# A change to a kernel

A Trainium2 kernel in raw Bass. Each change is traced through the code before it is run; then its result is given, and at the end why.

## The inputs

From the reference program:

~~~python
D_MODEL = 1024
BATCH = 1
SEQ = 256
DEPTH = 1
HEAD_DIM = 64
MOBA_HEADS = 4
MOBA_BLOCK = 256
MOBA_TOPK = 3
MOBA_Q_CHUNK = 32
FOX_HEADS = 4
ATTN_Q_BLOCK = 128
CONV_CH = 256
CONV_K = 31
MLA_HEADS = 4
MLA_Q_LORA = 256
MLA_KV_LORA = 128
MLA_NOPE = 64
MLA_ROPE = 32
MLA_V = 64
ROPE_THETA = 10000.0
BRANCH_W = 256
N_BRANCH = 4
N_GROUPS = 4
EXPERTS_PER_GROUP = 8
N_EXPERTS = N_GROUPS * EXPERTS_PER_GROUP
TOPK_IN_GROUP = 2
EXPERT_FF = 256
MOE_ROW_BLOCK = 128
NORM_EPS = 1e-6
NEG_INF = -1e30
MOBA_W = MOBA_HEADS * HEAD_DIM
FOX_W = FOX_HEADS * HEAD_DIM
IN_COLS = 3 * MOBA_W + 3 * FOX_W + FOX_HEADS + 2 * CONV_CH + MLA_Q_LORA + MLA_KV_LORA + MLA_ROPE
kernel_name = "hybrid_moba_fox_conv_mla_hmoe"
_drawn_inputs = setup_inputs
def setup_inputs(seed: int = 0) -> dict:
    key = jax.random.key(seed)
    ks = jax.random.split(key, 26)
    f32 = jnp.float32
    nrm = lambda k, shape, sc: jax.random.normal(k, shape, f32) * sc
    L = DEPTH
    return {
        "x": nrm(ks[0], (BATCH, SEQ, D_MODEL), 1.0),
        "norm1_g": 1.0 + nrm(ks[1], (L, D_MODEL), 0.02),
        "w_in": nrm(ks[2], (L, D_MODEL, IN_COLS), D_MODEL ** -0.5),
        "b_forget": 4.0 + nrm(ks[3], (L, FOX_HEADS), 0.5),
        "conv_w": nrm(ks[4], (L, CONV_K, CONV_CH), CONV_K ** -0.5),
        "conv_b": nrm(ks[5], (L, CONV_CH), 0.02),
        "conv_ln_g": 1.0 + nrm(ks[6], (L, CONV_CH), 0.02),
        "conv_ln_b": nrm(ks[7], (L, CONV_CH), 0.02),
        "mla_gq": 1.0 + nrm(ks[8], (L, MLA_Q_LORA), 0.02),
        "mla_wuq": nrm(ks[9], (L, MLA_Q_LORA, MLA_HEADS * (MLA_NOPE + MLA_ROPE)), MLA_Q_LORA ** -0.5),
        "mla_gkv": 1.0 + nrm(ks[10], (L, MLA_KV_LORA), 0.02),
        "mla_wukv": nrm(ks[11], (L, MLA_KV_LORA, MLA_HEADS * (MLA_NOPE + MLA_V)), MLA_KV_LORA ** -0.5),
        "w_gate": nrm(ks[12], (L, N_BRANCH, D_MODEL, D_MODEL), D_MODEL ** -0.5),
        "b_gate": nrm(ks[13], (L, N_BRANCH, D_MODEL), 0.02),
        "w_branch": nrm(ks[14], (L, N_BRANCH, BRANCH_W, D_MODEL), BRANCH_W ** -0.5),
        "w_out": nrm(ks[15], (L, D_MODEL, D_MODEL), D_MODEL ** -0.5),
        "norm2_g": 1.0 + nrm(ks[16], (L, D_MODEL), 0.02),
        "w_router_group": nrm(ks[17], (L, D_MODEL, N_GROUPS), D_MODEL ** -0.5),
        "b_router_group": nrm(ks[18], (L, N_GROUPS), 0.01),
        "w_router_expert": nrm(ks[19], (L, D_MODEL, N_EXPERTS), D_MODEL ** -0.5),
        "b_router_expert": nrm(ks[20], (L, N_EXPERTS), 0.01),
        "w_exp_gate": nrm(ks[21], (L, N_EXPERTS, D_MODEL, EXPERT_FF), D_MODEL ** -0.5),
        "w_exp_up": nrm(ks[22], (L, N_EXPERTS, D_MODEL, EXPERT_FF), D_MODEL ** -0.5),
        "w_exp_down": nrm(ks[23], (L, N_EXPERTS, EXPERT_FF, D_MODEL), EXPERT_FF ** -0.5),
        "final_g": 1.0 + nrm(ks[24], (D_MODEL,), 0.02),
    }
def setup_inputs(seed=0):
    import zlib
    import numpy as np
    out = dict(_drawn_inputs(seed))
    spreads = {}
    factors = {'conv_ln_b': 15.98,
     'mla_gq': 3.167,
     'mla_gkv': 4.641,
     'b_gate': 3.142,
     'b_router_group': 14.304,
     'b_router_expert': 27.202,
     'final_g': 23.252,
     'b_forget': 24.696,
     'conv_b': 5.073,
     'conv_ln_g': 8.0,
     'norm2_g': 4.47}
    for name, (base, spread) in spreads.items():
        noise = np.random.default_rng([zlib.crc32(name.encode()), seed]).standard_normal(out[name].shape)
        drawn = base * np.exp(spread * noise) if base else spread * noise
        out[name] = __import__('jax').numpy.asarray(drawn.astype(out[name].dtype))
    for name, factor in factors.items():
        out[name] = (out[name] * factor).astype(out[name].dtype)
    return out
~~~

## The kernel

This version passes the check below. Parts that the changes do not touch are left out, as marked.

~~~python
from contextlib import ExitStack
import numpy as np
import concourse.bass as bass
from concourse import mybir
F32 = mybir.dt.float32
F32R = mybir.dt.float32r
I32 = mybir.dt.int32
ALU = mybir.AluOpType
ACT = mybir.ActivationFunctionType
AXX = mybir.AxisListType.X
P = 128
D = 1024
T = 256
TT = T // P
KD = D // P
# ... lines 16 to 29 left out
STEP_FROM = (0, 4, 16, 8, 12, 24)
STEPS = len(STEP_FROM)
GROUPS = 2 * STEPS
# ... lines 33 to 45 left out
PARTW = 4 * 260
NPART = 4
# ... lines 48 to 69 left out
for _n, _c in (("ident", P), ("tri", 256), ("iota", STEP_SLOTS), ("down", EG),
# ... lines 71 to 75 left out
def shape_tables():
# ... lines 77 to 95 left out
    put("down", np.arange(EG) - 100)
    return t
def after(engine, semaphore, value):
    if not isinstance(value, int) or value > 0:
        engine.wait_ge(semaphore, value)
def trunk_kernel(nc, A, out):
    ctx = ExitStack()
    with ctx:
# ... lines 104 to 108 left out
        def alias(name, of, at, n, dt):
            return nc.alloc_sbuf_tensor_at(name, [P, n], dt, offset=placed[of] + 4 * at)[:, :]
        names = """params_in ident_in tables_in norm_in wmla_in bias_in router_in
# ... lines 112 to 121 left out
            rank_ps total_ps counts_sb sel_ready gather_ps xe_ready key_ready columns_ps places_ready rows_ps order_ready over_ready
            wselt_ps selt_sb hid_ps gate_ps hid_t hid_ready hidt_ps hidt_sb y_ps y_hi y_split o_ps
# ... lines 124 to 135 left out
        def area(at, n):
            return EX[:, mixer_area + at:mixer_area + at + n]
# ... lines 138 to 157 left out
        def carver(area_ap, size):
            used = [0]
            def carve(n, start=None):
                if start is not None:
# ... lines 162 to 215 left out
        HTTV = mo(512)
        HTT = HTTV.rearrange("p (a j c) -> p a j c", a=2, j=2)
# ... lines 218 to 281 left out
        HGB = vv(32)
        kept = carver(PAR[:, 2:NROWS], NROWS - 2)
        POS, KEPT_OG, KEPT_OE1, KEPT_OE2 = kept(NE), kept(TT * NG), kept(TT * EG), kept(TT * EG)
        CNT = HGB
        UNITS_OF = BR[:, 0:1 + MAX_UNITS]
        gap = (EXTRA_AT - MISC_AT) // 2
        LIST = alias("expert_list", "w_parts", MISC_AT, gap, I32)
        dd = carver(alias("destinations", "w_parts", MISC_AT + gap, gap, F32), gap)
        WGT = dd(4).rearrange("p (c t) -> p c t", c=2)
        DEST = dd(4).rearrange("p (c t) -> p c t", c=2)
        OVER = dd(4).rearrange("p (c t) -> p c t", c=2)
        AT = dd(4 * STEPS).rearrange("p (n c t) -> p n c t", c=2, t=TT)
        def rope_row(head):
            return 64 * (head % 2) + 32 * (head // 2)
        def par(name, i=0):
            c = ROWS[name] + i
            return PAR[:, c:c + 1]
        bank = [ctx.enter_context(nc.psum_tensor(f"bank{i}", [P, 512], F32)) for i in range(8)]
        PA, PB, BRB, S0, S1, PT, PV, MISC = bank
        OUT = (S0, S1, PT, PV)
        HT = (PA, PB, BRB, MISC)
# ... lines 303 to 309 stand in the diff
        out_v = out[0].rearrange("(t p) d -> p t d", p=P)
        w_in_v = A["w_in"][0].rearrange("(p k) n -> p k n", k=KD)
        w_out_v = A["w_out"][0].rearrange("(m p) n -> p m n", p=P)
        e_gate = A["w_exp_gate"][0].rearrange("e (p k) f -> e p (k f)", k=KD)
        e_up = A["w_exp_up"][0].rearrange("e (p k) f -> e p (k f)", k=KD)
        e_down = A["w_exp_down"][0].rearrange("e (p j) d -> e p (j d)", j=2)
        def unit_dma(n):
            raw = RAW[n % NRAW]
            if n < NIN:
                _, a, b = W_IN_UNITS[n]
                return raw[:, 0:8 * (b - a)].rearrange("p (k n) -> p k n", k=8), w_in_v[:, :, a:b]
            if n < NIN + NGATE:
                g = n - NIN
                i, u = BRANCHES[g // 4], g % 4
                cols = slice(u * 256, u * 256 + 256)
                return (raw[:, 0:2048].rearrange("p (k n) -> p k n", k=8),
                        A["w_gate"][0, i].rearrange("(p k) n -> p k n", k=8)[:, :, cols])
            u = n - NIN - NGATE
            return raw[:, 0:2048].rearrange("p (m n) -> p m n", m=2), w_out_v[:, 2 * u:2 * u + 2, :]
        def branch_dma(g):
            i, u = BRANCHES[g // 4], g % 4
# ... lines 331 to 334 left out
        def part(w, q, cols=slice(0, 1024)):
            at = (q % NPART) * PARTW
            return w[:, at + cols.start:at + cols.stop]
# ... lines 338 to 353 left out
        def part_slice(w, q, where):
            a, b, k = where
            if k is None:
                return part(w, q, slice(a, b))
            return part(w, q).rearrange("p (k n) -> p k n", k=k)[:, :, a:b]
        def tiles(n, pair):
            at = STEP_FROM[n]
            if at < WIDE:
                return [(at + 2 * pair + e, CAP_WIDE * e, CAP_WIDE) for e in range(2)]
            return [(at + 4 * pair + e, CAP_NARROW * e, CAP_NARROW) for e in range(4)]
        LOADS = []
        for g in range(GROUPS):
            for position, _, _ in tiles(g // 2, g % 2):
                LOADS += [(position, 0, g), (position, 1, g)]
            if g not in (0, GROUPS - 2):
                for early in range(g - 1 if g in (1, GROUPS - 1) else g, g + 1):
                    LOADS += [(position, 2, early) for position, _, _ in tiles(early // 2, early % 2)]
        LOAD_OF = {(position, kind): i for i, (position, kind, _) in enumerate(LOADS)}
        FIRST_SORTED = min(i for i, (position, _, _) in enumerate(LOADS) if position >= STATIC)
        LAST = len(LOADS)
        HALVED = range(LAST - 4, LAST)
        def given_back(i):
            _, kind, g = LOADS[i - RING]
            return (min(LOAD_OF[position, 0] for position, _, _ in tiles(g // 2, g % 2)), kind) if kind < 2 else (i - RING, kind)
        ISSUE = sorted(range(RING, LAST), key=given_back)
        def landed(i):
            return 16 * (i // RING + 1)
        def ring_loads(r):
            return len(range(r, len(LOADS), RING))
        def wide(pair, k):
# ... lines 384 to 391 stand in the diff
        ranks_read = {}
        block = ctx.enter_context(nc.Block())
        def f32(ap):
            return ap.bitcast(F32)
        def stripes(ap):
            return ap.rearrange("p (q k) -> p k q", k=KD)
        def by_k(ap):
            return ap.rearrange("p (k q) -> p k q", k=KD)
        @block.sync
        def _(sp):
            for t in range(TT):
                sp.dma_start(H[:, t, :], x_v[:, t, :]).then_inc(x_tile_in[t], 16)
            def load_unit(n):
                if n >= NRAW:
                    sp.wait_ge(s.w_lo, 2 * (n - NRAW) + 2)
                dst, src = unit_dma(n)
                if n:
                    sp.dma_start(dst, src).then_inc(raw_in[n % NRAW], 16)
                else:
                    sp.dma_start(dst[:, :, 0:P], src[:, :, 0:P]).then_inc(s.first_half, 16)
                    sp.dma_start(dst[:, :, P:2 * P], src[:, :, P:2 * P]).then_inc(raw_in[n % NRAW], 16)
# ... lines 413 to 475 left out
            def freed(i):
# ... lines 477 to 479 left out
                elif kind == 1:
# ... lines 481 to 551 left out
        def _(act):
# ... lines 553 to 565 left out
            def split_hi(q):
# ... lines 567 to 574 left out
                for where, raw in part_copies(q):
                    ins = nc.scalar.activation(part_slice(WH, q, where), raw, ACT.Copy)
# ... lines 577 to 579 left out
            for b in range(4):
                act.wait_ge(s.xt_ps, b + 1)
                for k in (2 * b, 2 * b + 1):
                    nc.scalar.activation(XH[:, k * T:(k + 1) * T], bank[4 + b][:, (k % 2) * T:(k % 2 + 1) * T], ACT.Copy,
# ... lines 584 to 596 left out
            def attend(p):
                b, hp = PAIRS[p]
                for h in range(2):
# ... lines 600 to 602 left out
                    nc.scalar.activation((PTS, PTS2)[h], (PT, MISC)[h][:, 0:384], ACT.Copy).then_inc(s.pt_sb, 1)
                act.wait_ge(s.pv_ps, 2 * p + 2)
                nc.scalar.activation(YT[b][:, hp, :], PV[:, 0:T], ACT.Copy).then_inc(s.attn_ready, 1)
            def projection(n):
# ... lines 607 to 610 left out
                if kind.endswith("q"):
                    nc.scalar.activation(flat(Q[b]), pb[:, :], ACT.Copy).then_inc(s.proj_evac, 1)
                else:
                    act.wait_ge(s.zeros_ready, 2)
                    for h in range(HEADS):
                        r = slice(64 * (h % 2), 64 * (h % 2) + 64)
                        ins = nc.scalar.activation(KB[b][r, h, :], pb[r, (h // 2) * T:(h // 2 + 1) * T], ACT.Copy)
                    ins.then_inc(s.proj_evac, 1)
            def merged_hi(m):
                act.wait_ge(s.merged, NGATE - 8 + m // 2 + 1)
                for i in (m, m + 1):
                    nc.scalar.activation(MH[:, i * T:(i + 1) * T], M[:, i * T:(i + 1) * T], ACT.Copy, scale=0.5)\
                        .then_inc(s.merge_hi, 1)
            def branch_x_hi(i):
# ... lines 625 to 633 left out
                nc.scalar.activation(BXH, YT[b], ACT.Copy).then_inc(s.branch_x_hi, 1)
            def branch_w_hi(g):
# ... lines 636 to 640 left out
                nc.scalar.activation(BWH[g % 2], BRAW[g % NRAW].rearrange("p (j n) -> p j n", j=2), ACT.Copy)\
                    .then_inc(s.branch_w_hi, 1)
            split_hi(1)
            for n in range(NIN + NGATE + 1):
# ... lines 645 to 657 left out
                if n == 1:
                    act.wait_ge(s.part_done, 2)
                    nc.scalar.activation(flat(CQ), PA[:, :], ACT.Copy)
                    nc.scalar.activation(TMPA, PA[:, :], ACT.Square).then_inc(s.cq_step, 1)
                if n == 2:
                    act.wait_ge(s.part_done, 4)
                    nc.scalar.activation(CKV, PB[:, 0:T], ACT.Copy)
# ... lines 665 to 676 left out
                if n == 6:
                    act.wait_ge(s.part_done, 12)
                    act.wait_ge(s.kpe_ps, 1)
                    nc.scalar.activation(TMPB, PB[:, :], ACT.Copy).then_inc(s.conv_a_sb, 1)
# ... lines 681 to 684 left out
                if n == 10:
                    act.wait_ge(s.part_done, 20)
                    nc.scalar.activation(VM[:, 0, :], PB[:, 0:T], ACT.Copy)
                    nc.scalar.activation(VM[:, 1, :], MISC[:, 0:T], ACT.Copy).then_inc(s.proj_evac, 1)
# ... lines 689 to 713 left out
            for t in range(TT):
# ... lines 715 to 720 left out
                def residual_hi():
                    act.wait_ge(s.h_rstd, t + 1)
                    nc.scalar.activation(by_k(XH[:, t * D:(t + 1) * D]), stripes(H[:, t, :]), ACT.Copy, scale=RS[:, t:t + 1])\
                        .then_inc(s.hs_hi, 1)
                residual_root()
                residual_hi()
                if t == 0:
                    for quarter in range(3):
                        act.wait_ge(s.hst_ps, quarter + 1)
                        nc.scalar.activation(M[:, quarter * 512:(quarter + 1) * 512], HT[quarter][:, :], ACT.Copy).then_inc(s.hst_sb_act, 1)
            act.wait_ge(s.total_ps, 1)
            nc.scalar.activation(CNT, S0[:, 0:NE], ACT.Copy).then_inc(s.counts_sb, 1)
            act.wait_ge(s.router_exp, 1)
            nc.scalar.activation(RB[:, 8:16], RB[:, 0:8], ACT.Exp).then_inc(s.router_exp, 1)
            act.wait_ge(s.router_exp, 3)
            nc.scalar.activation(RB[:, 18:20], RB[:, 16:18], ACT.Exp).then_inc(s.router_exp, 1)
            def tanh_gate(n, pair):
                after(act, s.hid_ps, n * 2 + pair + 1)
                if not (isinstance(n, int) and n == 0):
                    after(act, s.hid_ready, n * 2 + pair)
                nc.scalar.activation(TH[:, pair, :], hidden_bank(n, pair)[:, 0:FF], ACT.Tanh, scale=0.5).then_inc(s.hid_t, 1)
# ... lines 742 to 748 stand in the diff
                for k in (2 * b, 2 * b + 1):
                    nc.scalar.activation(M[:, k * T:(k + 1) * T], src[:, (k % 2) * T:(k % 2 + 1) * T], ACT.Copy,
                                         scale=G2[:, k:k + 1]).then_inc(s.xe_ready, 1)
            def step(n, gathering=False):
                tanh_gate(n, 0)
                y_high(n, 0, 0)
# ... lines 755 to 776 stand in the diff
                take_gathered(0, b, bank[b])
            first_step()
            for n in range(1, STEPS - 1):
                step(n, True)
            count = act.value_load(LIST[0:1, NE:NE + 1], min_val=0, max_val=MAX_OVER)
            n = STEPS - 1
            tanh_gate(n, 0)
            act.wait_ge(s.final_g_ps, 1)
            for half in range(2):
                nc.scalar.activation(FG[:, half * 512:half * 512 + 512], (STEP_Y, SPARE)[half][:, :], ACT.Copy)\
                    .then_inc(s.final_g_ready, 1)
            tanh_gate(n, 1)
            act.wait_ge(s.warm, 2)
            warm_roots()
            y_high(n, 0, 0)
            y_high(n, 0, 1)
            act.wait_ge(s.y_ps, n * 4 + 3)
            nc.scalar.activation(LAST_Y[:, 0, :], HIDDEN[:, :], ACT.Copy, scale=WS[:, 1:2]).then_inc(s.y_hi, 1)
            def square(t, half, total):
                return nc.scalar.activation(SQUARES[2 * half + t], ACC[2 * t + half][:, :], ACT.Square, accum_out=total[:, t:t + 1])
            act.wait_ge(s.half_added, 1)
            square(0, 0, SS).then_inc(s.final_sq, 1)
            act.wait_ge(s.y_ps, n * 4 + 4)
            nc.scalar.activation(LAST_Y2[:, 0:T], STEP_Y[:, 0:T], ACT.Copy, scale=WS[:, 1:2]).then_inc(s.y_hi, 1)
            act.wait_ge(s.half_added, 2)
            square(1, 0, SS).then_inc(s.final_sq, 1)
            with act.If(count > 0):
                with act.Fori(0, count) as j:
                    for b in range(4):
                        take_gathered(j + STEPS, b, gather_bank(STEPS, b))
                    step(j + STEPS)
                act.wait_ge(s.o_ps, count * 4 + 2 * GROUPS)
# ... lines 809 to 817 left out
            for t in range(TT):
                act.wait_ge(s.o_ps, count * 4 + (2 * GROUPS - 1 + t))
# ... lines 820 to 823 left out
            for t in range(TT):
                act.wait_ge(s.final_rstd, t + 1)
                nc.scalar.activation(YOUT[:, t, 0:512], YOUT[:, t, 0:512], ACT.Copy, scale=RS[:, t:t + 1]).then_inc(s.first_half_out, 1)
        @block.vector
        def _(dve):
# ... lines 829 to 865 left out
            def logits(p):
# ... lines 867 to 873 left out
                for h in range(2):
# ... lines 875 to 880 left out
                    elif b == 1:
# ... lines 882 to 924 left out
            for n in range(NIN + NGATE + 1):
# ... lines 926 to 976 left out
                if n == 5:
                    dve.wait_ge(s.kpe_ps, 1)
                    for h in range(HEADS):
                        at = rope_row(h)
                        ins = V.tensor_copy(KPE[at:at + 32, h, :], S1[at:at + 32, 0:T])
# ... lines 982 to 985 left out
                    for h in range(HEADS):
                        at = 64 * (h % 2)
                        r = slice(at, at + HEADS)
                        ins = V.tensor_scalar(CB[r, h, :], MISC[r, T:2 * T], TABS[r, at + h:at + h + 1], -8.0, ALU.mult, ALU.mult)
# ... lines 990 to 1079 left out
            def below(n):
                return tab("down")[:, 0:n]
# ... lines 1082 to 1153 left out
            def order_places():
                dve.wait_ge(s.columns_ps, 1)
                olink(V.tensor_copy(COLS[some, :], STEP_Y[some, 64:66]))
# ... lines 1157 to 1162 left out
            def order_rows():
                dve.wait_ge(s.places_ready, 2)
                dve.wait_ge(s.rows_ps, 1)
                olink(V.tensor_copy(POS, STEP_Y[:, 128:128 + NE]))
                V.tensor_copy(LIST[0:1, 0:NE], STEP_Y[0:1, 96:96 + NE]).then_inc(s.order_ready, 1)
# ... lines 1168 to 1227 left out
                for t in range(TT):
                    V.tensor_tensor(WSEL[:, t, :].rearrange("p (e c) -> p e c", e=QUAD),
                                    f32(SEL[:, t, :]).rearrange("p (e c) -> p e c", e=QUAD),
                                    WT[:, t, n * QUAD:(n + 1) * QUAD].unsqueeze(2).to_broadcast([P, QUAD, CAP_WIDE]), ALU.mult)\
                        .then_inc(s.wsel_ready, 1)
            def place(n, part, place):
                after(dve, s.wselt_ps, n * 2)
                after(dve, s.gather_ps, n * 4)
                slot = tab("iota")[:, 0:STEP_SLOTS]
                for t in range(TT):
                    V.tensor_scalar(SEL[:, t, :], slot, place(0, t), None, ALU.is_equal).then_inc(s.sel_part, 1)
                    V.tensor_scalar(WSEL[:, t, :], slot, place(0, t), WGT[:, 0, t:t + 1], ALU.is_equal, ALU.mult)\
                        .then_inc(s.wsel_part, 1)
                    if t:
                        after(dve, s.wsel_ready, n * 2 + 1)
                    V.tensor_scalar(WSEL2, slot, place(1, t), WGT[:, 1, t:t + 1], ALU.is_equal, ALU.mult).then_inc(s.wsel_part, 1)
                    after(dve, s.sel_part, part * 2 + t + 1)
                    V.scalar_tensor_tensor(SEL[:, t, :], slot, place(1, t), f32(SEL[:, t, :]), ALU.is_equal, ALU.add)\
                        .then_inc(s.sel_chain, 1)
                    after(dve, s.wsel_part, part * 4 + 2 * t + 2)
# ... lines 1248 to 1254 stand in the diff
                after(dve, s.hid_t, n * 2 + pair + 1)
                V.scalar_tensor_tensor(TH[:, pair, :], TH[:, pair, :], 1.0, hidden_bank(n, pair)[:, 0:FF], ALU.add, ALU.mult)\
                    .then_inc(s.step_chain, 1)
                after(dve, s.step_chain, n * 2 + pair + 1)
                V.scalar_tensor_tensor(TH[:, pair, :], TH[:, pair, :], 0.5, hidden_bank(n, pair)[:, FF:2 * FF], ALU.mult, ALU.mult)\
                    .then_inc(s.hid_ready, 1)
            def hidden_t(n, pair):
                after(dve, s.hidt_ps, n * 2 + pair + 1)
                V.tensor_copy(HTT[:, pair, :, :], turned_bank(n, pair)[:, 0:T].rearrange("p (j c) -> p j c", j=2))\
                    .then_inc(s.hidt_sb, 1)
            def slot_weights(n, pair):
                after(dve, s.wselt_ps, n * 2 + pair + 1)
                V.reduce_max(WS[:, pair:pair + 1], TURNED[:, 0:T], AXX).then_inc(s.slot_weight, 1)
                after(dve, s.slot_weight, n * 2 + pair + 1)
                V.tensor_scalar(SELT[:, pair, :], TURNED[:, 0:T], 0.0, None, ALU.is_gt).then_inc(s.selt_sb, 1)
            def step(n, select_next=None):
                hidden(n, 0)
                hidden_t(n, 0)
                slot_weights(n, 1)
                y_low(n, 0, 0)
                y_low(n, 0, 1)
                if select_next is not None:
# ... lines 1277 to 1283 stand in the diff
            def select_sorted(n):
                olink(V.tensor_scalar(AT[:, n], DEST, -1.0 * STEP_SLOTS * n, None, ALU.add))
                place(n, n - 2, lambda c, t: AT[:, n, c, t:t + 1])
            for t in range(TT):
                token_ranks(t)
                quad(0, t)
            for half in range(2):
                residual_lo(1, half)
            dve.wait_ge(s.counts_sb, 1)
            order_keys()
            differences()
            router_weights()
            weigh_quad(0)
            order_places()
            for t in range(TT):
                quad(1, t)
            order_rows()
            hidden(0, 0)
            hidden_t(0, 0)
            slot_weights(0, 0)
            hidden(0, 1)
            slot_weights(0, 1)
            y_low(0, 0, 0)
            hidden_t(0, 1)
# ... lines 1308 to 1315 stand in the diff
                step(n, lambda: select_sorted(n + 1))
                if n == LIST_AFTER:
                    overflow_list(n)
            dve.wait_ge(s.over_ready, 1)
            count = dve.value_load(LIST[0:1, NE:NE + 1], min_val=0, max_val=MAX_OVER)
            n = STEPS - 1
            hidden(n, 0)
            hidden_t(n, 0)
            V.tensor_tensor(DIAGONAL.rearrange("p (q k) -> p q k", k=KD), ident.unsqueeze(2).to_broadcast([P, P, KD]),
                            FG_COLS.unsqueeze(1).to_broadcast([P, P, KD]), ALU.mult).then_inc(s.diagonal_ready, 1)
            slot_weights(n, 1)
            hidden(n, 1)
            hidden_t(n, 1)
            y_low(n, 0, 0)
            y_low(n, 0, 1)
            dve.wait_ge(s.y_hi, n * 4 + 3)
            V.scalar_tensor_tensor(LAST_Y[:, 1, :], HIDDEN[:, :], WS[:, 1:2], f32(LAST_Y[:, 0, :]), ALU.mult, ALU.subtract)\
                .then_inc(s.y_split, 1)
            def first_half(t):
                return V.tensor_tensor(YOUT[:, t, 0:512], ACC[2 * t][:, :], FG[:, 0:512], ALU.mult)
            dve.wait_ge(s.final_g_ready, 2)
# ... lines 1337 to 1339 left out
            V.tensor_scalar(LAST_Y2[:, T:2 * T], SPARE[:, 0:T], WS[:, 1:2], None, ALU.mult).then_inc(s.y_split, 1)
            dve.wait_ge(s.final_sq, 2)
            link(first_half(1))
            with dve.If(count > 0):
                with dve.Fori(0, count) as j:
                    place(j + STEPS, j + (STEPS - 2), lambda c, t: OVER[:, c, t:t + 1])
                    after(dve, s.sel_chain, j * 2 + (2 * STEPS + 2))
                    after(dve, s.wsel_ready, j * 2 + (2 * STEPS + 2))
                    V.tensor_scalar(OVER, OVER, -1.0 * STEP_SLOTS, None, ALU.add).then_inc(s.over_moved, 1)
                    after(dve, s.over_moved, j + 1)
                    slot_weights(j + STEPS, 0)
                    step(j + STEPS)
# ... lines 1352 to 1363 left out
        def _(pe):
# ... lines 1365 to 1477 left out
            for n in range(NIN + NGATE):
# ... lines 1479 to 1546 left out
                elif n == 9:
# ... lines 1548 to 1550 left out
                else:
# ... lines 1552 to 1554 left out
                    elif n == 4:
                        pe.wait_ge(s.fox_f, 1)
                    elif n == 5:
                        pe.wait_ge(s.proj_evac, 1)
                    elif n == 6:
                        pe.wait_ge(s.proj_evac, 2)
                    elif n == 7:
                        pe.wait_ge(s.conv_a_sb, 1)
                    elif n == 8:
                        pe.wait_ge(s.conv_t, 1)
                    elif n == NIN:
                        pe.wait_ge(s.proj_evac, 4)
                    elif n == NIN + 1:
                        pe.wait_ge(s.proj_evac, 5)
                    elif n > NIN + 1:
# ... lines 1570 to 1618 left out
            for t in range(TT):
                for k in range(KD):
# ... lines 1621 to 1623 left out
                    at = 64 * (k % 2)
                    ins = mm(S0[at:at + 64, t * P:(t + 1) * P], WRP[:, k, :], M[:, (t * KD + k) * P:(t * KD + k + 1) * P],
# ... lines 1626 to 1628 left out
            for t in range(TT):
                ins = mm(S0[:, TT * P + t * 36:TT * P + (t + 1) * 36], HALF_LOGITS[:, t * P:(t + 1) * P], BOTH_HALVES,
                         start=True, stop=True)
            ins.then_inc(s.logits_ps, 1)
            def keep_awake(b, count, columns=512):
                for _ in range(count):
                    mm(bank[b][:, 0:columns], M[:, 0:P], M[:, 0:columns], start=True, stop=True)
            for i, (t, half) in enumerate(OUT_ORDER):
                ins = mm(ACC[i][:, :], ident, H[:, t, half * 512:half * 512 + 512], start=True, stop=True)
            ins.then_inc(s.acc_ready, 1)
            pe.wait_ge(s.sel_ready, 1)
            o32 = RB[:, RB_O32:RB_O32 + TT * NE].rearrange("p (t e) -> p t e", t=TT)
            mm(PB[:, 0:NE], tri0, o32[:, 0, :], start=True, stop=True).then_inc(s.rank_ps, 1)
            mm(BRB[:, 0:NE], ones_mat, o32[:, 0, :], start=True, stop=False)
            mm(BRB[:, 0:NE], tri0, o32[:, 1, :], start=False, stop=True).then_inc(s.rank_ps, 1)
            mm(S0[:, 0:NE], ones_mat, o32[:, 0, :], start=True, stop=False)
            mm(S0[:, 0:NE], ones_mat, o32[:, 1, :], start=False, stop=True).then_inc(s.total_ps, 1)
            keep_awake(0, 1, T)
            xe = M[:, :].rearrange("p (k c) -> p k c", k=KD)
            xh4 = XH[:, :].rearrange("p (t k q) -> p t k q", t=TT, k=KD)
            xl4 = XL[:, :].rearrange("p (t k q) -> p t k q", t=TT, k=KD)
# ... lines 1650 to 1659 stand in the diff
                        sel = SEL[:, t, :]
                        mm(dst, xh4[:, t, k, :], sel, start=(t == 0), stop=False)
                        ins = mm(dst, xl4[:, t, k, :], sel, start=False, stop=(t == TT - 1))
                ins.then_inc(s.gather_ps, 1)
            def select_t(n, pair):
                if pair == 0:
                    after(pe, s.wsel_ready, n * 2 + 2)
                    after(pe, s.hidt_sb, n * 2)
                else:
                    after(pe, s.selt_sb, n * 2 + 1)
                for t in range(TT):
                    ins = transpose(TURNED[:, t * P:(t + 1) * P], WSEL[:, t, pair * P:(pair + 1) * P])
                ins.then_inc(s.wselt_ps, 1)
            def arrived(position, kind):
                i = LOAD_OF[position, kind]
                pe.wait_ge(exp_in[i % RING], landed(i))
            def order_columns():
                pe.wait_ge(s.key_ready, 1)
                mm(STEP_Y[0:NE, 64:65], KEY_ROW, ones_mat[0:1, 0:1], start=True, stop=True)
                mm(STEP_Y[0:NE, 65:66], tab("iota", slice(0, 1))[:, 0:NE], ones_mat[0:1, 0:1], start=True, stop=True)\
                    .then_inc(s.columns_ps, 1)
            def order_lists():
                pe.wait_ge(s.places_ready, 2)
                mm(STEP_Y[0:1, 96:96 + NE], COLUMNS[0:NE, 1:2], PLACES[0:NE, 1, :], start=True, stop=True)
                mm(STEP_Y[:, 128:128 + NE], ones_mat[0:NE, :], PLACES[0:NE, 2, :], start=True, stop=True).then_inc(s.rows_ps, 1)
            def hidden(n, pair, awake=None):
                if n:
                    after(pe, s.hid_ready, n * 2 + pair)
                if pair == 0 and n:
                    pe.wait_ge(s.xe_ready, n * 8 + KD)
                for up, signal in enumerate((s.gate_ps, s.hid_ps)):
                    for position, _, _ in tiles(n, pair):
                        arrived(position, up)
                        if awake is not None and not up:
                            keep_awake(awake, 1)
                    if n == 0 and pair and up:
                        hidden_t(0, 0)
                    for k in range(KD):
                        if n == 0 and pair == 0:
                            if not up:
                                pe.wait_ge(s.xe_ready, max(k + 1, 2))
                            if k == 4:
                                (order_columns, order_lists)[up]()
                        for position, at, width in tiles(n, pair):
                            x = xe[:, k, pair * P + at:pair * P + at + width]
                            w = ring_slot(LOAD_OF[position, up] % RING)[:, k * FF:(k + 1) * FF]
                            ins = mm(hidden_bank(n, pair)[at:at + width, up * FF:(up + 1) * FF], x, w,
                                     start=(k == 0), stop=(k == KD - 1), skip_group_check=True)
                    ins.then_inc(signal, 1)
            def over_hidden(n, pair, j):
                pe.wait_ge(s.hid_ready, n * 2 + pair)
                pe.wait_ge(s.xe_ready, n * 8 + KD)
                for slot in (2 * pair, 2 * pair + 1):
                    pe.wait_ge(exp_in[slot], j * 16 + 16 * (ring_loads(slot) + 1))
                for k in range(KD):
                    ins = mm(HIDDEN[:, :], xe[:, k, pair * P:(pair + 1) * P], wide(pair, k),
                             start=(k == 0), stop=(k == KD - 1))
                ins.then_inc(s.hid_ps, 1)
            def hidden_t(n, pair):
                after(pe, s.hid_ready, n * 2 + pair + 1)
                if pair:
                    after(pe, s.selt_sb, n * 2 + 2)
                h2 = TH[:, pair, :].rearrange("p (f j) -> p f j", j=2)
                for j in range(2):
                    ins = transpose(turned_bank(n, pair)[:, j * P:(j + 1) * P], h2[:, :, j])
                ins.then_inc(s.hidt_ps, 1)
            def down(n, pair, half, gathering=False):
                if half == 0:
                    after(pe, s.hidt_sb, n * 2 + pair + 1)
                    after(pe, s.y_split, n * 4 + 2 * pair)
                    if n == 0 and pair == 0:
                        pe.wait_ge(s.order_ready, 1)
                elif n == 0 and pair == 0:
                    pe.wait_ge(s.hid_ready, 2)
# ... lines 1734 to 1745 stand in the diff
                for position, at, width in tiles(STEPS - 1, 1):
                    w = ring_slot(LOAD_OF[position, 2] % RING)[:, j * D + columns.start:j * D + columns.stop]
                    ins = mm(bank_cols[at:at + width, :], HTT[:, 1, j, at:at + width], w,
                             start=(j == 0), stop=(j == 1), skip_group_check=True)
                return ins
            def last_step(n):
                select_t(n, 0)
                hidden(n, 0)
                scatter(n - 1, 1)
                hidden_t(n, 0)
                select_t(n, 1)
                pe.wait_ge(s.diagonal_ready, 1)
                mm(STEP_Y[:, :], ones_mat, DIAGONAL[:, 0:512], start=True, stop=True)
                pe.wait_ge(s.hidt_sb, n * 2 + 1)
                mm(SPARE[:, :], ones_mat, DIAGONAL[:, 512:D], start=True, stop=True).then_inc(s.final_g_ps, 1)
                pe.wait_ge(s.hid_ready, n * 2 + 1)
                keep_awake(0, AWAKE)
                pe.wait_ge(s.selt_sb, n * 2 + 2)
                hidden(n, 1, 2)
                pe.wait_ge(s.final_g_ready, 2)
                keep_awake(1, 2)
                hidden_t(n, 1)
                keep_awake(1, 2)
                down(n, 0, 0)
                down(n, 0, 1)
# ... lines 1771 to 1773 left out
                last_product(HIDDEN[:, :], slice(0, 512), 0)
                last_product(HIDDEN[:, :], slice(0, 512), 1).then_inc(s.y_ps, 1)
                scatter_half(n, 0, 1)
                pe.wait_ge(s.y_split, n * 4 + 3)
                for t in range(TT):
                    lhs = SELT[:, 1, t * P:(t + 1) * P]
                    mm(ACC[2 * t][:, :], lhs, LAST_Y[:, 0, :], start=False, stop=False, skip_group_check=True)
                    mm(ACC[2 * t][:, :], lhs, LAST_Y[:, 1, :], start=False, stop=True, skip_group_check=True).then_inc(s.half_added, 1)
                for position, _, _ in tiles(n, 1)[:-1]:
                    arrived(position, 2)
                pe.wait_ge(s.last_quarter, 16)
                last_product(STEP_Y[:, 0:T], slice(512, 768), 0)
                last_product(SPARE[:, 0:T], slice(768, 1024), 0)
                arrived(tiles(n, 1)[-1][0], 2)
                last_product(STEP_Y[:, 0:T], slice(512, 768), 1).then_inc(s.y_ps, 1)
                last_product(SPARE[:, 0:T], slice(768, 1024), 1).then_inc(s.last_ps, 1)
                for t in range(TT):
                    lhs = f32(SELT[:, 1, t * P:(t + 1) * P])
                    pe.wait_ge(s.y_hi, n * 4 + 4)
                    mm(ACC[2 * t + 1][:, 0:T], lhs, LAST_Y2[:, 0:T], start=False, stop=True, skip_group_check=True)
                    pe.wait_ge(s.y_split, n * 4 + 4)
                    mm(ACC[2 * t + 1][:, T:2 * T], lhs, LAST_Y2[:, T:2 * T], start=False, stop=True, skip_group_check=True)\
                        .then_inc(s.o_ps, 1)
            def over_down(n, pair, half, j):
                if half == 0:
                    pe.wait_ge(s.hidt_sb, n * 2 + pair + 1)
# ... lines 1800 to 1806 stand in the diff
            def scatter_part(n, pair, t, half):
                after(pe, s.y_split, n * 4 + 2 * pair + half + 1)
                lhs = SELT[:, pair, t * P:(t + 1) * P]
                mm(ACC[2 * t + half][:, :], lhs, y_part(0, half), start=False, stop=False, skip_group_check=True)
                ins = mm(ACC[2 * t + half][:, :], lhs, y_part(1, half), start=False, stop=True, skip_group_check=True)
                if half:
                    ins.then_inc(s.o_ps, 1)
            def scatter(n, pair):
                for t, half in OUT_ORDER:
                    scatter_part(n, pair, t, half)
            def scatter_half(n, pair, half):
# ... lines 1818 to 1823 stand in the diff
                if n:
                    scatter(n - 1, 1)
                hidden_t(n, 0)
                select_t(n, 1)
                down(n, 0, 0)
                down(n, 0, 1)
# ... lines 1830 to 1842 stand in the diff
                select_t(0, 0)
                down(0, 0, 0)
                select_t(0, 1)
# ... lines 1846 to 1857 stand in the diff
                pe.wait_ge(s.sel_chain, t + 1)
                for low, parts in enumerate((xh4, xl4)):
                    pe.wait_ge(*((s.hs_split, 2 * t + 2) if low else (s.hs_hi, t + 1)))
                    for k in range(KD):
                        if t == 0 and low == 0 and k == 4:
                            pe.wait_ge(s.router_chain, ranks_read[1])
                        if t == 0 and low == 0 and k == 6:
                            pe.wait_ge(s.counts_sb, 1)
                        ins = mm(first_gather(k), parts[:, t, k, :], SEL[:, t, :], start=(t == 0 and low == 0 and k % 2 == 0),
                                 stop=(t == TT - 1 and low == 1), skip_group_check=True)
                        if t == TT - 1 and low and k % 2:
                            ins.then_inc(s.gather_ps, 1)
            first_step()
            for n in range(1, STEPS - 1):
                step(n)
            count = pe.value_load(LIST[0:1, NE:NE + 1], min_val=0, max_val=MAX_OVER)
            last_step(STEPS - 1)
            with pe.If(count > 0):
                with pe.Fori(0, count) as j:
                    n = j + STEPS
                    pe.wait_ge(s.y_hi, n * 4)
                    pe.wait_ge(s.y_split, n * 4)
                    for b in range(4):
                        gather_part(n, b)
                    select_t(n, 0)
                    over_hidden(n, 0, j)
                    hidden_t(n, 0)
# ... lines 1885 to 1888 left out
                    scatter(n, 0)
                    hidden_t(n, 1)
                    over_down(n, 1, 0, j)
                    over_down(n, 1, 1, j)
                    scatter(n, 1)
# ... lines 1894 to 1912 left out
~~~

## The check

Each version is built for the chip and then run in the instruction-level simulator with its race detector on. The run must end, and the outputs must be finite and agree with the reference within bounds. A version can fail by a data race, a semaphore race, a deadlock, NaN or inf, wrong values, a read of memory that it has not written, or a refusal by the build. The simulator fills memory that was never written with NaN and refuses most reads of bytes that still belong to an earlier tile.

## Change 1, to the kernel above

~~~diff
--- before.py
+++ after.py
@@ -303,7 +303,9 @@
         HIDDEN, STEP_Y, TURNED, SPARE = bank[0:4]
         ACC = bank[4:8]
         def gather_bank(n, b):
-            return (HIDDEN, SPARE)[b % 2] if isinstance(n, int) and n == 1 else (SPARE, HIDDEN)[b % 2]
+            if isinstance(n, int) and n < STEPS:
+                return ((HIDDEN, HIDDEN, TURNED, HIDDEN) if n == 1 else (SPARE, STEP_Y, HIDDEN, HIDDEN))[b]
+            return (SPARE, HIDDEN)[b % 2]
         def hidden_bank(n, pair):
             return SPARE if isinstance(n, int) and n == 0 and pair else HIDDEN
         x_v = A["x"][0].rearrange("(t p) d -> p t d", p=P)
@@ -384,8 +386,9 @@
             return RING_PAIRS[pair].rearrange("p a (k f) -> p a k f", k=KD)[:, :, k, :]
         def y_part(low, half):
             return YP[:, low, half * 512:half * 512 + 512]
-        def y_bank(pair, half, gathering):
-            return STEP_Y if half == 0 or (pair == 1 and gathering) else SPARE
+        def y_bank(n, pair, half, gathering):
+            turned = pair and gathering and n > 0
+            return (SPARE, STEP_Y)[half] if turned else (STEP_Y, SPARE)[half]
         def turned_bank(n, pair):
             return TURNED if pair else HIDDEN if isinstance(n, int) and n == 0 else SPARE
         PAIRS = [(3, 0), (3, 1), (1, 0), (1, 1), (0, 0), (0, 1)]
@@ -742,7 +745,9 @@
             def y_high(n, pair, half, gathering=False):
                 after(act, s.y_ps, n * 4 + 2 * pair + half + 1)
                 after(act, s.selt_sb, n * 2 + pair + 1)
-                nc.scalar.activation(y_part(0, half), y_bank(pair, half, gathering)[:, :], ACT.Copy,
+                if gathering and half == 0:
+                    act.wait_ge(s.o_ps, n * 4 + 2)
+                nc.scalar.activation(y_part(0, half), y_bank(n, pair, half, gathering)[:, :], ACT.Copy,
                                      scale=WS[:, pair:pair + 1]).then_inc(s.y_hi, 1)
             def take_gathered(n, b, src):
                 after(act, s.gather_ps, n * 4 + b + 1)
@@ -755,22 +760,18 @@
                 y_high(n, 0, 1)
                 tanh_gate(n, 1)
                 if gathering:
-                    take_gathered(n + 1, 0, gather_bank(n + 1, 0))
-                    take_gathered(n + 1, 1, gather_bank(n + 1, 1))
-                y_high(n, 1, 0)
-                if gathering:
-                    take_gathered(n + 1, 2, gather_bank(n + 1, 2))
-                    take_gathered(n + 1, 3, gather_bank(n + 1, 3))
+                    for b in range(4):
+                        take_gathered(n + 1, b, gather_bank(n + 1, b))
+                y_high(n, 1, 0, gathering)
                 y_high(n, 1, 1, gathering)
             def first_step():
                 tanh_gate(0, 0)
                 tanh_gate(0, 1)
                 y_high(0, 0, 0)
                 y_high(0, 0, 1)
-                take_gathered(1, 0, gather_bank(1, 0))
-                y_high(0, 1, 0)
-                for b in range(1, 4):
+                for b in range(4):
                     take_gathered(1, b, gather_bank(1, b))
+                y_high(0, 1, 0, True)
                 y_high(0, 1, 1, True)
             act.wait_ge(s.router_in, 64)
             for b in range(4):
@@ -1248,7 +1249,7 @@
                     V.tensor_tensor(WSEL[:, t, :], WSEL[:, t, :], WSEL2, ALU.add).then_inc(s.wsel_ready, 1)
             def y_low(n, pair, half, gathering=False):
                 after(dve, s.y_hi, n * 4 + 2 * pair + half + 1)
-                V.scalar_tensor_tensor(y_part(1, half), y_bank(pair, half, gathering)[:, :],
+                V.scalar_tensor_tensor(y_part(1, half), y_bank(n, pair, half, gathering)[:, :],
                                        WS[:, pair:pair + 1], f32(y_part(0, half)),
                                        ALU.mult, ALU.subtract).then_inc(s.y_split, 1)
             def hidden(n, pair):
@@ -1277,7 +1278,7 @@
                     select_next()
                 hidden(n, 1)
                 hidden_t(n, 1)
-                y_low(n, 1, 0)
+                y_low(n, 1, 0, select_next is not None)
                 y_low(n, 1, 1, select_next is not None)
                 if select_next is not None:
                     slot_weights(n + 1, 0)
@@ -1308,8 +1309,8 @@
             y_low(0, 0, 1)
             weigh_quad(1)
             places()
-            y_low(0, 1, 0)
             destinations()
+            y_low(0, 1, 0, True)
             y_low(0, 1, 1, True)
             slot_weights(1, 0)
             for n in range(1, STEPS - 1):
@@ -1650,10 +1651,14 @@
             def gather_part(n, b):
                 if b == 0:
                     after(pe, s.sel_chain, n * 2 + 2)
-                if b == 1 and not (isinstance(n, int) and n == 1):
-                    pe.wait_ge(s.hid_ready, n * 2)
-                if b >= 2:
-                    pe.wait_ge(s.xe_ready, n * 8 + 2 * b - 2)
+                if isinstance(n, int):
+                    if (n == 1 and b == 1) or b == 3:
+                        pe.wait_ge(s.xe_ready, n * 8 + (2 if b == 1 else 4 if n == 1 else 6))
+                else:
+                    if b == 1:
+                        pe.wait_ge(s.hid_ready, n * 2)
+                    if b >= 2:
+                        pe.wait_ge(s.xe_ready, n * 8 + 2 * b - 2)
                 for k in (2 * b, 2 * b + 1):
                     dst = gather_bank(n, b)[:, (k % 2) * T:(k % 2 + 1) * T]
                     for t in range(TT):
@@ -1734,12 +1739,12 @@
                 if half == 0:
                     for position, _, _ in tiles(n, pair):
                         arrived(position, 2)
-                elif pair and gathering:
-                    pe.wait_ge(s.y_split, n * 4 + 3)
+                if pair and gathering and n:
+                    pe.wait_ge(s.xe_ready, n * 8 + KD + 2 + 2 * half)
                 for j in range(2):
                     for position, at, width in tiles(n, pair):
                         w = ring_slot(LOAD_OF[position, 2] % RING)[:, j * D + half * 512:j * D + half * 512 + 512]
-                        ins = mm(y_bank(pair, half, gathering)[at:at + width, :], HTT[:, pair, j, at:at + width], w,
+                        ins = mm(y_bank(n, pair, half, gathering)[at:at + width, :], HTT[:, pair, j, at:at + width], w,
                                  start=(j == 0), stop=(j == 1), skip_group_check=True)
                 ins.then_inc(s.y_ps, 1)
             def last_product(bank_cols, columns, j):
@@ -1800,7 +1805,7 @@
                     pe.wait_ge(s.y_split, n * 4 + 2 * pair)
                     pe.wait_ge(exp_in[4 + pair], j * 16 + 16 * (ring_loads(4 + pair) + 1))
                 for f in range(2):
-                    ins = mm(y_bank(pair, half, False)[:, :], HTT[:, pair, f, :],
+                    ins = mm(y_bank(n, pair, half, False)[:, :], HTT[:, pair, f, :],
                              ring_slot(4 + pair)[:, f * D + half * 512:f * D + half * 512 + 512],
                              start=(f == 0), stop=(f == 1))
                 ins.then_inc(s.y_ps, 1)
@@ -1818,6 +1823,8 @@
                 for t in range(TT):
                     scatter_part(n, pair, t, half)
             def step(n):
+                if n == 1:
+                    pe.wait_ge(s.xe_ready, 2 * KD - 2)
                 if n:
                     select_t(n, 0)
                 hidden(n, 0)
@@ -1830,13 +1837,13 @@
                 hidden(n, 1)
                 pe.wait_ge(s.y_split, n * 4 + 2)
                 gather_part(n + 1, 0)
+                gather_part(n + 1, 1)
+                hidden_t(n, 1)
+                gather_part(n + 1, 2)
+                down(n, 1, 0, True)
+                down(n, 1, 1, True)
+                gather_part(n + 1, 3)
                 scatter(n, 0)
-                hidden_t(n, 1)
-                gather_part(n + 1, 1)
-                down(n, 1, 0, True)
-                gather_part(n + 1, 2)
-                gather_part(n + 1, 3)
-                down(n, 1, 1, True)
             def first_step():
                 hidden(0, 0)
                 hidden(0, 1)
@@ -1846,12 +1853,12 @@
                 down(0, 0, 1)
                 hidden_t(0, 1)
                 gather_part(1, 0)
-                scatter(0, 0)
                 down(0, 1, 0, True)
+                down(0, 1, 1, True)
                 gather_part(1, 1)
                 gather_part(1, 2)
                 gather_part(1, 3)
-                down(0, 1, 1, True)
+                scatter(0, 0)
             def first_gather(k):
                 return bank[k // 2][:, (k % 2) * T:(k % 2 + 1) * T]
             for t in range(TT):
~~~

### Trace

**1. Hunks in order.**
- `gather_bank`: step 1 uses HIDDEN, HIDDEN, TURNED, HIDDEN. Steps 2 to 5 use SPARE, STEP_Y, HIDDEN, HIDDEN. Larger or register n keeps SPARE/HIDDEN.
- `y_bank`: gains n. Pair 1 while gathering with n > 0 uses SPARE then STEP_Y, otherwise STEP_Y then SPARE.
- ACT `y_high`: new `o_ps` wait at `n * 4 + 2`.
- ACT `step` and `first_step`: all four takes now precede both pair-1 `y_high` calls.
- DVE `y_low`: passes n and gathering. In step 0, `y_low(0, 1, 0)` moves behind `destinations()`.
- PE `gather_part`: new `xe_ready` waits for int n.
- PE `down`: the `y_split n*4+3` wait goes and `xe_ready` waits come. `over_down` only passes n.
- PE `step`: an `xe_ready` 14 wait at n = 1, and gathers and downs moved ahead of `scatter(n, 0)`. `first_step` is reordered likewise.

**2. Counts.** `take_gathered` adds 2 to `xe_ready` per b, so gather n ends at 8n+8. `scatter` adds one `o_ps` per t at half 1, so `scatter(n, 0)` ends at 4n+2. The seeding loop puts `OUT_ORDER[i]` in `ACC[i]`, and scatter uses `ACC[2 * t + half]`. The order is therefore (0,0),(0,1),(1,0),(1,1), and the second increment sits on the very last matmul. The Trainium skill's TensorE page says matmuls start and complete in program order, so that increment covers the whole scatter.

**3. PE first step, banks.** `down(0, 0, 0)` fills STEP_Y, `down(0, 0, 1)` fills SPARE, and `hidden_t(0, 1)` fills TURNED. Is HIDDEN free for `gather_part(1, 0)`? Its last use was `turned_bank(0, 0)`, and `down(0, 0, 0)` waited `hidt_sb` 1.
`down(0, 1, 0, True)` takes STEP_Y because n is 0. Its `y_split` 2 wait covers both pair-0 `y_low` reads, each itself behind `y_high`. `down(0, 1, 1, True)` reuses SPARE, which the same wait released; the removed `y_split` 3 wait served the former second use of STEP_Y.

**4. Gathers of step 1.** b=1 reuses HIDDEN after `xe_ready` 10, which is take 0. b=2 goes into TURNED with no wait of its own. Could DVE still read TURNED? `slot_weights(0, 1)` finished by `selt_sb` 2, waited in `hidden_t(0, 1)`; the turned hidden was read by `hidt_sb` 2, waited in `down(0, 1, 0)`. Both precede on PE. b=3 waits `xe_ready` 12, which is take 1, the previous reader of HIDDEN.
TURNED is next written by `select_t(1, 0)`, and the new `pe.wait_ge(s.xe_ready, 2 * KD - 2)` is 14, meaning take 2 is over. `hidden(1, 0)` writes HIDDEN only after 16.

**5. YP hazard in step 0.** `down(0, 1, *)` now comes before `scatter(0, 0)`, so `y_ps` 3 no longer proves that the scatter has read `y_part(0, 0)`. `act.wait_ge(s.o_ps, n * 4 + 2)` is 2 here, the end of `scatter(0, 0)`. Half 1 follows on the same queue. `y_low` writes its parts after `y_hi` 3 and 4, hence after the same event. The overwrite is ordered.

**6. Cycle in step 0?** ACT `y_high(0, 1, 0)` needs `o_ps` 2, from PE behind `gather_part(1, 3)`, which needs `xe_ready` 12. ACT gives that in takes 0 and 1, earlier on its queue. Takes 2 and 3 need `gather_ps` 7 and 8, which PE issues without pair-1 `y_hi`. `scatter(0, 0)` needs `y_split` 2, produced before `places()`. The bodies of `places` and `destinations` are left out; both already preceded `y_low(0, 1, 1)`, and `y_split` 3 is first needed by `scatter(0, 1)` in step 1. Progress holds.

**7. Middle step, n = 1, PE.** After `scatter(0, 1)` (`y_split` 4, freeing both STEP_Y and SPARE), `hidden_t(1, 0)` writes SPARE, and `down(1, 0, *)` write STEP_Y and then SPARE, the latter after `hidt_sb` 3.
- `y_split` 6 frees both; `gather_part(2, 0)` takes SPARE and `(2, 1)` STEP_Y, covered by that one wait.
- `hidden_t(1, 1)` waits `hid_ready` 4, so ACT tanh and DVE have finished with HIDDEN; `gather_part(2, 2)` then writes it.
- `down(1, 1, 0)` writes SPARE after `xe_ready` 8+8+2 = 18, take 0. `down(1, 1, 1)` writes STEP_Y after 20, take 1.
- `gather_part(2, 3)` writes HIDDEN after 16+6 = 22, take 2. `hidden(2, 0)` waits 24.

Readers name the same banks: ACT and DVE pass `gathering` True for both halves.

**8. Cycle in the middle step?** ACT runs tanh(1,0), two `y_high`, tanh(1,1), takes 0 to 3, then `y_high(1, 1, 0)`. Take 2 needs `hidden_t(1, 1)` on PE, hence DVE `hidden(1, 1)`, hence tanh(1,1): already issued. Take 3 needs the downs, which need takes 0 and 1, `hidt_sb` 4 and weights. `o_ps` 6 then follows, because `scatter(1, 0)` needs only `y_split` 6. DVE `select_sorted(2)` needs `wselt_ps` 4 and `gather_ps` 8, both earlier. The body of `freed` is left out, but the order of weight-consuming products on PE is unchanged and gathers load no weights. No cycle appears.

**9. Other shared buffers.** M is rewritten by take 0 only after `gather_ps` of the next gather, issued behind `hidden(n, 1)`, its last reader. `SELT[:, 0]` is rewritten after `wselt_ps` from `select_t(n+1, 0)`, behind the moved `scatter(n, 0)`. `WS[:, 0]` changes after `y_low(n, 0, 1)` has waited on the ACT reads.

**10. Last trips.** n = 4 gathers for 5 with the same banks. In `last_step(5)`, `scatter(4, 1)` waits `y_split` 20, freeing SPARE and STEP_Y before `hidden_t(5, 0)` and the `DIAGONAL` product. `down(5, 0, *)` has gathering False, so it uses STEP_Y then SPARE as before.

**11. Overflow loop.** ACT passes `gather_bank(STEPS, b)`: 6 < 6 is false, giving SPARE/HIDDEN, matching PE's register n. `pair and gathering and n > 0` stops at the false `gathering`, so no register is compared. `gather_part` keeps its old waits in the else branch.

**12. Weighing.** Operands stay legal: PSUM reads on ACT and DVE, one PSUM tensor input per DVE instruction, matmuls into single banks. The riskiest access is the early pair-1 product with YP reuse, closed by the `o_ps` wait at `n * 4 + 2`; next is TURNED as a gather bank, closed by `xe_ready` 14. No fault was found, so the version is expected to pass.

Verdict before the run: it passes the check (chance of passing: 91 in 100).

### Result

The version passed the check. It also gave the right result on a Trainium2 chip.

## Why change 1 passed

A near version failed with a data race:

~~~text
PsumBankConflict: PSUM bank conflict (core 0): PE WRITE(bank2) and the earlier Activation READ(bank2) both use PSUM bank 2, partitions 0-31, and nothing orders them: the earlier instruction is Activation instruction #236 and engine PE is only synchronized with Activation instructions through #234.
Prior Instruction I-1415 : ACT Activation out=[dt.float32@merged_t_set+1280:[[2048, 128], [1, 256]]] in=[dt.float32@bank2_set+256:[[512, 128], [1, 256]], 0, dt.float32@vectors_set+120:[[258, 128], [1, 1]], 0] func=ActivationFunctionType.Copy  update:S[xe_ready]++1
[cut]
~~~

From that version to this one:

~~~diff
--- before.py
+++ after.py
@@ -1824,4 +1824,6 @@
                     scatter_part(n, pair, t, half)
             def step(n):
+                if n == 1:
+                    pe.wait_ge(s.xe_ready, 2 * KD - 2)
                 if n:
                     select_t(n, 0)
~~~

The place most easily broken is TURNED (`bank[2]`) between two steps. `gather_bank` now puts gather 1, b=2 there, as `(HIDDEN, HIDDEN, TURNED, HIDDEN)` shows, and ACT copies it out in take 2, raising `xe_ready` to 8+6 = 14. The next TensorE writer of TURNED is `select_t(1, 0)`. Its own waits are `wsel_ready` and `hidt_sb`, neither raised by ACT. The last `xe_ready` wait before it is 12, in `gather_part(1, 3)`; `hidden(1, 0)` waits 16 only after it. `pe.wait_ge(s.xe_ready, 2 * KD - 2)`, 16-2 = 14, closes exactly that gap.

The near version lacks those two lines. Its message names an ACT copy writing `merged_t_set+1280`, that is 5*256, so k=5, from `bank2_set+256`, the second half of TURNED. That is take 2's second copy. PE is synchronized through #234, consistent with k=3 and value 12; #236 is k=5 and value 14. The PE instruction is not named in the printed part; likely it is the first transpose of `select_t(1, 0)`.

The rule is in the message and in the Trainium skill's PSUM page: two engines on one bank and quadrant need an ordering. Before the change, gather 1 used only HIDDEN and SPARE, so TURNED needed no such wait. Later gathers avoid TURNED too.

The trace in hindsight. Step 4 decided it: it puts b=2 in TURNED, names `select_t(1, 0)` as its next writer, and reads the new wait as 14, "meaning take 2 is over". The near version's conflict on bank 2 confirms that this wait is needed. None of the steps fails. Step 12 ranked the YP reuse above TURNED; the near run tested only TURNED, and removing the `o_ps` wait was not run. Steps 6 and 8 leaned on unprinted bodies (`places`, `destinations`, `freed`); the pass settles that no deadlock arose there in this run.

To carry over. When a change moves a gather into a PSUM bank that another product also fills, find that bank's next TensorE writer and check that a wait before it counts the last evacuating copy, not merely the copy before it.
